# A change to a kernel

A Trainium2 kernel in Tile for eight cores. Each change is traced through the code before it is run; then its result is given, and at the end why.

## The inputs

From the reference program:

~~~python
D_MODEL = 1024
BATCH = 1
SEQ = 256
DEPTH = 2
CHUNK = 64
N_MIXERS = 2
LRU_WIDTH = D_MODEL
LRU_BLOCKS = 8
LRU_BLOCK = LRU_WIDTH // LRU_BLOCKS
CONV_WIDTH = 4
LRU_C = 8.0
FOX_HEADS = 16
FOX_HEAD_DIM = D_MODEL // FOX_HEADS
Q_BLOCK = 2 * CHUNK
D_FF = 7 * D_MODEL // 2
N_EXPERTS = 8
TOP_K = 2
RMS_EPS = 1e-6
N_LRU = (DEPTH + 1) // 2
N_FOX = DEPTH // 2
N_DENSE = (DEPTH + 1) // 2
N_MOE = DEPTH // 2
kernel_name = "hybrid_rglru_fox_moe_trunk"
_drawn_inputs = setup_float32
def setup_float32(seed: int = 0) -> dict:
    key = jax.random.key(0)
    ks = jax.random.split(key, 24)
    f32 = jnp.float32
    nrm = lambda k, shape, s: jax.random.normal(k, shape, f32) * s
    D = D_MODEL
    u = jax.random.uniform(ks[8], (N_LRU, LRU_WIDTH), f32, minval=0.9, maxval=0.999)
    a0 = u ** (1.0 / LRU_C)
    log_lambda = jnp.log(a0) - jnp.log1p(-a0)
    return {
        "x": nrm(ks[0], (BATCH, SEQ, D), 1.0),
        "norm_mix": 1.0 + nrm(ks[1], (DEPTH, D), 0.01),
        "norm_ffn": 1.0 + nrm(ks[2], (DEPTH, D), 0.01),
        "lru_w_in": nrm(ks[3], (N_LRU, D, 2 * LRU_WIDTH), D ** -0.5),
        "lru_conv_w": nrm(ks[4], (N_LRU, CONV_WIDTH, LRU_WIDTH), CONV_WIDTH ** -0.5),
        "lru_conv_b": nrm(ks[5], (N_LRU, LRU_WIDTH), 0.01),
        "lru_w_a": nrm(ks[6], (N_LRU, LRU_BLOCKS, LRU_BLOCK, LRU_BLOCK), LRU_BLOCK ** -0.5),
        "lru_b_a": nrm(ks[7], (N_LRU, LRU_WIDTH), 0.01),
        "lru_w_x": nrm(ks[9], (N_LRU, LRU_BLOCKS, LRU_BLOCK, LRU_BLOCK), LRU_BLOCK ** -0.5),
        "lru_b_x": nrm(ks[10], (N_LRU, LRU_WIDTH), 0.01),
        "lru_log_lambda": log_lambda,
        "lru_w_out": nrm(ks[11], (N_LRU, LRU_WIDTH, D), LRU_WIDTH ** -0.5),
        "fox_w_in": nrm(ks[12], (N_FOX, D, 4 * D + FOX_HEADS), D ** -0.5),
        "fox_b_f": jax.random.uniform(ks[13], (N_FOX, FOX_HEADS), f32, minval=1.0, maxval=6.0),
        "fox_q_gain": 1.0 + nrm(ks[14], (N_FOX, FOX_HEAD_DIM), 0.01),
        "fox_k_gain": 1.0 + nrm(ks[15], (N_FOX, FOX_HEAD_DIM), 0.01),
        "fox_w_out": nrm(ks[16], (N_FOX, D, D), D ** -0.5),
        "ffn_w_gate": nrm(ks[17], (N_DENSE, D, D_FF), D ** -0.5),
        "ffn_w_up": nrm(ks[18], (N_DENSE, D, D_FF), D ** -0.5),
        "ffn_w_down": nrm(ks[19], (N_DENSE, D_FF, D), D_FF ** -0.5),
        "moe_router": nrm(ks[20], (N_MOE, D, N_EXPERTS), D ** -0.5),
        "moe_w_gate": nrm(ks[21], (N_MOE, N_EXPERTS, D, D_FF), D ** -0.5),
        "moe_w_up": nrm(ks[22], (N_MOE, N_EXPERTS, D, D_FF), D ** -0.5),
        "moe_w_down": nrm(ks[23], (N_MOE, N_EXPERTS, D_FF, D), D_FF ** -0.5),
    }
def setup_float32(seed=0):
    import zlib
    import numpy as np
    out = dict(_drawn_inputs(seed))
    spreads = {}
    factors = {'lru_b_a': 8.0, 'lru_b_x': 4.031, 'fox_q_gain': 4.012, 'fox_k_gain': 4.042}
    for name, (base, spread) in spreads.items():
        noise = np.random.default_rng([zlib.crc32(name.encode()), seed]).standard_normal(out[name].shape)
        drawn = base * np.exp(spread * noise) if base else spread * noise
        out[name] = __import__('jax').numpy.asarray(drawn.astype(out[name].dtype))
    for name, factor in factors.items():
        out[name] = (out[name] * factor).astype(out[name].dtype)
    return out
def setup_inputs():
    return {k: jnp.asarray(v).astype(jnp.bfloat16) for k, v in setup_float32(0).items()}
~~~

## The kernel

This version passes the check below. Parts that the changes do not touch are left out, as marked.

~~~python
from concourse import mybir
from concourse.masks import make_identity
import concourse.bass as bass
import concourse.dve_ops as dve_ops
BF = mybir.dt.bfloat16
F32 = mybir.dt.float32
HF = mybir.dt.float16
ACTF = mybir.ActivationFunctionType
ALU = mybir.AluOpType
AX = mybir.AxisListType
ALLC = ("core_a", "core_b", "hbm")
G = [list(range(8))]
EPS = 1e-6
NEG = -1.0e30
def input_shard_spec():
    return {
        "norm_ffn": (None, ALLC),
        "lru_conv_w": (None, None, ALLC),
        "lru_conv_b": (None, ALLC),
        "lru_w_a": (None, ALLC, None, None),
        "lru_b_a": (None, ALLC),
        "lru_w_x": (None, ALLC, None, None),
# ... lines 23 to 34 left out
def kernel(tc, ins, outs):
    nc = tc.nc
    S, D, FF, E = 256, 1024, 448, 8
    FT, FP = 4, 112
    bulk_dmas = []
    def bulk(out, in_, depth=4):
        i = nc.sync.dma_start(out=out, in_=in_)
        if len(bulk_dmas) >= depth:
            tc.add_manual_dep(i.ins, bulk_dmas[-depth].ins.name,
                              mybir.DependencyInfo(mybir.DependencyClass.Sync, mybir.DependencyReason.DATA),
                              reason="keep the DMA queue short")
        bulk_dmas.append(i)
        return i
# ... lines 48 to 53 left out
    ):
# ... lines 55 to 61 left out
        NOSYNC = mybir.DependencyInfo(mybir.DependencyClass.NoSync, mybir.DependencyReason.DATA)
        def act(*args, **kw):
            i = nc.scalar.activation(*args, **kw)
            if act_state["pending"] is not None:
                tc.add_manual_dep(i.ins, act_state["pending"].ins.name, NOSYNC, reason="table set")
                act_state["pending"] = None
            act_state["last"] = i
            return i
        def table(name):
            p = nc.scalar.preload_act_table_set(name)
            if act_state["last"] is not None:
                tc.add_manual_dep(p.ins, act_state["last"].ins.name, NOSYNC, reason="table set")
            act_state["pending"] = p
        def order(first, second):
            tc.add_manual_dep(second.ins, first.ins.name, NOSYNC, reason="order on one engine")
        LNEXP = "natural_log_exp_and_others"
        table(LNEXP)
        class ap:
            @staticmethod
            def tile(shape, dt, name, tag=None):
                n = mybir.dt.size(dt)
                for d in shape[1:]:
                    n *= d
                if n <= 512 or name.endswith("_r") or name == "x0s" or name == "dgc":
                    return ap0.tile(shape, dt, name=name, tag=tag or name)
                if n <= 1056:
                    return p1k.tile(shape, dt, name=name, tag="t1k")
                if n <= 2048:
                    return p2k.tile(shape, dt, name=name, tag="t2k")
                return p4k.tile(shape, dt, name=name, tag="t4k")
        def bank(name, dt=F32, n=512):
            return pp.tile([128, n], dt, name=name, tag="b")
        one128 = cp.tile([128, 128], BF, name="one128")
        nc.vector.memset(one128[:], 1.0)
        ident = cp.tile([128, 128], BF, name="ident")
        make_identity(nc, ident[:])
        xt = ap.tile([128, 2, D], BF, name="xt")
        prm0 = ap0.tile([16, 128], BF, name="prm0")
        prma = ap0.tile([5, 128], BF, name="prma")
        prmb = ap0.tile([4, 128], BF, name="prmb")
        prm2 = ap0.tile([4, 128], BF, name="prm2")
        lam = ap0.tile([128, 1], BF, name="lam")
        nc.scalar.dma_start(out=prm0[:], in_=ins["norm_mix"][:, :].rearrange("l (k p) -> (l k) p", p=128))
        for n, eng in ((0, nc.sync), (1, nc.scalar)):
            eng.dma_start(out=xt[:, n], in_=ins["x"][0][n * 128 : n * 128 + 128, :])
        pid = nc.sync.partition_id()
        pid_s = nc.scalar.partition_id()
        nc.gpsimd.dma_start(out=lam[:], in_=ins["lru_log_lambda"][0:1, :].rearrange("o p -> p o"))
        nc.gpsimd.dma_start(out=prma[0:4, :], in_=ins["lru_conv_w"][0])
        nc.gpsimd.dma_start(out=prma[4:5, :], in_=ins["lru_conv_b"][:, :])
        w_in = wp.tile([128, 8, 2, 128], BF, name="w_in")
        for j in (1, 0):
            for hk in range(2):
                nc.sync.dma_start(
                    out=w_in[:, hk * 4 : hk * 4 + 4, j, :],
                    in_=ins["lru_w_in"][0][:, bass.ds(pid * 128 + j * D, 128)].rearrange("(k p) c -> p k c", p=128)[:, hk * 4 : hk * 4 + 4])
# ... lines 118 to 120 left out
        w_a = wp.tile([128, 2, 128], BF, name="w_a")
        nc.sync.dma_start(out=w_a[:, 0, :], in_=ins["lru_w_a"][0, 0])
        nc.sync.dma_start(out=w_a[:, 1, :], in_=ins["lru_w_x"][0, 0])
        wo1 = wp.tile([128, 8, 128], BF, name="wo1")
        for hk in range(2):
            bulk(wo1[:, hk * 4 : hk * 4 + 4], ins["lru_w_out"][0].rearrange("(k p) c -> p k c", p=128)[:, hk * 4 : hk * 4 + 4])
        nc.sync.dma_start(out=prm2[0:1, :], in_=ins["norm_mix"][1:2, bass.ds(pid * 128, 128)])
        bf2 = ap0.tile([128, 2], BF, name="bf2")
        nc.sync.dma_start(out=bf2[:], in_=ins["fox_b_f"][:, bass.ds(pid * 2, 2)].broadcast_to([128, 2]))
        wf16 = ap0.tile([128, 16], BF, name="wf16")
        nc.sync.dma_start(out=wf16[:], in_=ins["fox_w_in"][0][bass.ds(pid * 128, 128), 4 * D : 4 * D + 16])
        wf = fp.tile([128, 8, 2, FF], BF, name="wf")
        for a, nm in ((0, "ffn_w_gate"), (1, "ffn_w_up")):
            for hk in range(4):
                bulk(wf[:, hk * 2 : hk * 2 + 2, a, :],
                     ins[nm][0].rearrange("(k p) f -> p k f", p=128)[:, hk * 2 : hk * 2 + 2, :])
        wfd = fp.tile([FP, FT, D], BF, name="wfd")
        for hk in range(4):
            bulk(wfd[:, hk, :], ins["ffn_w_down"][0][hk * FP : hk * FP + FP, :])
        for r, nm in ((1, "fox_q_gain"), (2, "fox_k_gain")):
            for h in range(2):
                nc.gpsimd.dma_start(out=prm2[r : r + 1, h * 64 : h * 64 + 64], in_=ins[nm][:, :])
        wqkg = wp.tile([128, 8, 3, 128], BF, name="wqkg")
        wvf = wp.tile([128, 8, 128], BF, name="wvf")
        fw = ins["fox_w_in"][0]
        for j, blk in ((0, 0), (1, 1), (2, 3)):
            for hk in range(2):
                bulk(wqkg[:, hk * 4 : hk * 4 + 4, j, :],
                     fw[:, bass.ds(pid * 128 + blk * D, 128)].rearrange("(k p) c -> p k c", p=128)[:, hk * 4 : hk * 4 + 4])
        for hk in range(2):
            bulk(wvf[:, hk * 4 : hk * 4 + 4, 0:128],
                 fw[:, bass.ds(pid * 128 + 2 * D, 128)].rearrange("(k p) c -> p k c", p=128)[:, hk * 4 : hk * 4 + 4])
        wo2 = wp.tile([128, 8, 128], BF, name="wo2")
        for hk in range(2):
            bulk(wo2[:, hk * 4 : hk * 4 + 4], ins["fox_w_out"][0].rearrange("(k p) c -> p k c", p=128)[:, hk * 4 : hk * 4 + 4])
        wr = ap0.tile([128, E], BF, name="wr")
        nc.gpsimd.dma_start(out=wr[:], in_=ins["moe_router"][0])
        gbc = ap0.tile([128, 128], BF, name="gbc")
        bones = ap0.tile([128, 128], F32, name="bones")
        nc.vector.memset(bones[:], 0.0)
        for h in range(2):
            nc.vector.memset(bones[h * 64 : h * 64 + 64, h * 64 : h * 64 + 64], 1.0 / 64)
        ucum = ap0.tile([128, 2, S], BF, name="ucum")
        nc.gpsimd.memset(ucum[:], -1.0)
        for n in range(2):
            nc.gpsimd.affine_select(out=ucum[:, n, :], in_=ucum[:, n, :], pattern=[[1, S]], compare_op=ALU.is_ge,
                                    fill=0.0, base=-128 * n, channel_multiplier=-1)
        cmask = ap0.tile([128, 128], BF, name="cmask")
        nc.gpsimd.memset(cmask[:], 0.0)
        nc.gpsimd.affine_select(out=cmask[:], in_=cmask[:], pattern=[[-1, 128]], compare_op=ALU.is_ge,
                                fill=NEG, base=0, channel_multiplier=1)
        ustr = cp.tile([128, 128], BF, name="ustr")
        nc.gpsimd.memset(ustr[:], 1.0)
        nc.gpsimd.affine_select(out=ustr[:], in_=ustr[:], pattern=[[1, 128]], compare_op=ALU.is_gt,
                                fill=0.0, base=0, channel_multiplier=-1)
        iot = cp.tile([128, 512], HF, name="iot")
        nc.gpsimd.iota(iot[:], pattern=[[1, 512]], base=0, channel_multiplier=0, allow_small_or_imprecise_dtypes=True)
        ones1 = ap0.tile([128, 1], F32, name="ones1")
        nc.vector.memset(ones1[:], 1.0)
        identf = cp.tile([128, 128], F32, name="identf")
        idf_i = nc.vector.tensor_copy(identf[:], ident[:])
        epst = cp.tile([128, 1], F32, name="epst")
        nc.vector.memset(epst[:], EPS)
        tiny = ap0.tile([128, 1], F32, name="tiny")
        nc.vector.memset(tiny[:], 1e-30)
        WB = 2 * 7168 + 8192
        EXP = (1, 2, 3, 4, 5, 6, 7, 0)
        def load_expert(pool, e, off):
            w = pool.tile([128, 8, 2, FF], BF, name="wgu%d" % e, offset=off)
            wd = pool.tile([128, FT, D], BF, name="wd%d" % e, offset=off + 14336)
            for a, nm in ((0, "moe_w_gate"), (1, "moe_w_up")):
                for hk in range(4):
                    bulk(w[:, hk * 2 : hk * 2 + 2, a, :],
                         ins[nm][0, EXP[e]].rearrange("(k p) f -> p k f", p=128)[:, hk * 2 : hk * 2 + 2, :])
            if e < 4:
                nc.gpsimd.memset(wd[0:64, 3, :], 0.0)
            src = ins["moe_w_down"][0, EXP[e]]
            for hk in range(3):
                bulk(wd[:, hk, :], src[hk * 128 : hk * 128 + 128, :])
            bulk(wd[64:128, 3, :], src[384:448, :])
            return w, wd
        experts = [load_expert(ma, e, e * WB) for e in range(4)]
        def allgather(name, mine, small=None, parts=2):
            every = ap.tile([128, 8, S], mine.dtype, name=name)
            shared = [every[:]]
            if small is not None:
                sev = ap.tile([128, 8, parts], F32, name=name + "_ss")
                shared.append(sev[:])
            with tc.collective(replica_groups=G, shared_outs=shared, sems=len(shared)) as cc:
                inc = cc.remote_dma_broadcast_einops(every[:], mine, remote_sem=cc.sems[0], repeat="R p f -> S p R f")
                if small is not None:
                    how = dict(repeat="R p f -> S p R f") if parts == 2 else dict(rearrange="R p S f -> S p R f")
                    inc2 = cc.remote_dma_broadcast_einops(sev[:], small, remote_sem=cc.sems[1], **how)
                cc.wait_inc(cc.sems[0], inc, acquire=[every[:]])
                if small is not None:
                    cc.wait_inc(cc.sems[1], inc2, acquire=[sev[:]])
            if small is None:
                return every
            return every, sev
        def local_ss(xr, name, xg=None, wfc=None):
            sq = ap.tile([128, S], F32, name=name + "_sq")
            act(sq[:], xr, ACTF.Square)
            ps = bank(name + "_lss")
            for n in range(2):
                nc.tensor.matmul(ps[:, n : n + 1], lhsT=sq[:, n * 128 : n * 128 + 128], rhs=ones1[:], start=True, stop=True)
            if xg is None:
                o = ap.tile([128, 2], F32, name=name + "_lso")
                nc.vector.tensor_copy(o[:], ps[:, 0:2])
                return o
            pf = bank(name + "_pf")
            for n in range(2):
                nc.tensor.matmul(pf[:, n * 16 : n * 16 + 16], lhsT=xg[:, n * 128 : n * 128 + 128], rhs=wfc[:], start=True, stop=True)
            o = ap.tile([128, 8, 6], F32, name=name + "_lso")
            nc.vector.tensor_copy(o[:, :, 2:6].rearrange("p c (n h) -> p c n h", n=2),
                                  pf[:, 0:32].rearrange("p (n c h) -> p c n h", n=2, c=8))
            nc.vector.tensor_copy(o[:, :, 0:2], ps[:, 0:2].unsqueeze(1).broadcast_to([128, 8, 2]))
            return o
        def rstd(ss, name, after=None):
            rt = ap.tile([128, 2], F32, name=name + "_rt")
            ln = ap.tile([128, 2], F32, name=name + "_lnt")
            act(ln[:], ss, ACTF.Ln, bias=epst[:], scale=1.0 / D)
            act(rt[:], ln[:], ACTF.Exp, scale=-0.5)
            rb = ap.tile([128, 2, 128], F32, name=name + "_rb")
            i = nc.vector.tensor_copy(rb[:], rt[:].unsqueeze(2).broadcast_to([128, 2, 128]))
            if after is not None:
                order(after, i)
            return rt, rb
        def spread(rb, name):
            ps = bank(name + "_rsp")
            for n in range(2):
                nc.tensor.transpose(ps[:, n * 128 : n * 128 + 128], rb[:, n], identf[:])
            rs = ap.tile([128, S], F32, name=name + "_rs")
            nc.scalar.copy(rs[:], ps[:, 0:S])
            return rs
        def total(sev, name):
            ss = ap.tile([128, sev.shape[-1]], F32, name=name + "_sst")
            nc.vector.tensor_reduce(ss[:], sev[:].rearrange("p r n -> p n r"), AX.X, ALU.add)
            return ss[:]
        def finish(name, ps, resid, residg, g, wfc=None):
            xg = ap.tile([128, S], HF, name=name + "_g")
            nc.vector.scalar_tensor_tensor(xg[:], ps, g, residg[:], ALU.mult, ALU.add)
            xr = ap.tile([128, S], F32, name=name + "_r")
            nc.vector.tensor_tensor(xr[:], ps, resid[:], ALU.add)
            warm(bank(name + "_wm"), 6, xg[:])
            return xg, local_ss(xr[:], name, None if wfc is None else xg, wfc), xr
        def scaled(x, g, name):
            o = ap.tile([128, S], F32, name=name + "_r")
            nc.gpsimd.tensor_scalar(o[:], x[:], g, None, ALU.mult)
            return o
        def warm(b, n, src, w=None, after=None):
            for _ in range(n):
                i = nc.tensor.matmul(b[:, 0 : src.shape[-1]], lhsT=one128[:] if w is None else w, rhs=src, start=True, stop=True)
                if after is not None:
                    order(after, i)
        sp = ap.tile([128, 8], F32, name="sp")
# ... lines 276 to 279 left out
        ss0 = ap.tile([128, 2], F32, name="ss0")
        for n in range(2):
            junk = p2k.tile([128, D], BF, name="junk", tag="t2k")
            act(junk[:], xt[:, n], ACTF.Square, accum_out=ss0[:, n : n + 1])
        xT = ap.tile([128, 8, S], HF, name="xT")
# ... lines 285 to 289 left out
        gm = ap.tile([128, 16], F32, name="gm")
# ... lines 291 to 296 left out
        def scale_x(n, k0, k1):
            return nc.vector.tensor_tensor(xT[:, k0:k1, n * 128 : n * 128 + 128],
                                           tp[n][:].rearrange("p (k t) -> p k t", k=8)[:, k0:k1, :],
                                           gm[:, k0:k1].unsqueeze(2).broadcast_to([128, k1 - k0, 128]), ALU.mult)
# ... lines 301 to 313 left out
        xbs = ap.tile([128, S], F32, name="xbs")
        xbs_i = act(xbs[:], xb[:, 0:S], ACTF.Copy)
        table("exp_and_others")
        pva = cp.tile([128, 6], F32, name="pva")
        nc.vector.tensor_copy(pva[:, 0:5], pps[:, 16:21])
        dgc = ap.tile([128, 4, 128], BF, name="dgc")
# ... lines 320 to 326 left out
        xpad = ap.tile([128, S + 4], HF, name="xpad", tag="xpad")
# ... lines 328 to 335 left out
        pv = cp.tile([128, 4], F32, name="pv")
        xcb = ap.tile([128, S], HF, name="xcb")
# ... lines 338 to 343 left out
        hb = ap.tile([128, 2], F32, name="hb")
# ... lines 345 to 350 left out
        yy = ap.tile([128, S], F32, name="yy")
        rsv = ap.tile([128, S], F32, name="rsv")
# ... lines 353 to 355 left out
        y2 = ap.tile([128, S], F32, name="y2")
# ... lines 357 to 359 left out
        th = ap.tile([128, 2, S], F32, name="th")
        for j in range(2):
            act(th[:, j], gp[:, j * S : j * S + S], ACTF.Tanh, bias=hb[:, j : j + 1], scale=0.5)
        tl = ap.tile([128, S], F32, name="tl")
        act(tl[:], th[:, 0], ACTF.Tanh, bias=psp4, scale=psp4)
        aa = ap.tile([128, S], F32, name="aa")
        act(aa[:], th[:, 0], ACTF.Exp, bias=nsp4, scale=nsp4)
        gy = ap.tile([128, S], F32, name="gy")
        act(gy[:], y2[:], ACTF.Tanh, scale=0.7978845608028654)
        table(LNEXP)
        gx = ap.tile([128, S], F32, name="gx")
        nc.vector.scalar_tensor_tensor(gx[:], th[:, 1], 1.0, xcb[:], ALU.add, ALU.mult)
        lv = ap.tile([128, S], F32, name="lv")
        nc.vector.tensor_tensor(lv[:], aa[:], aa[:], ALU.mult)
        nc.vector.scalar_tensor_tensor(lv[:], lv[:], 1.0, tl[:], ALU.add, ALU.mult)
        l1 = ap.tile([128, S], F32, name="l1")
        act(l1[:], lv[:], ACTF.Ln, bias=tiny[:])
        ml = ap.tile([128, S], F32, name="ml")
        ml_i = act(ml[:], l1[:], ACTF.Exp, scale=0.5)
        nc.vector.scalar_tensor_tensor(gy[:], gy[:], 1.0, yy[:], ALU.add, ALU.mult)
        bb = ap.tile([128, S], F32, name="bb")
# ... lines 381 to 384 left out
        hs = ap.tile([128, S], F32, name="hs")
        nc.vector.tensor_tensor_scan(hs[:], aa[:], bb[:], 0.0, ALU.mult, ALU.add)
        g1 = ap.tile([128, S], HF, name="g1")
        nc.vector.tensor_tensor(g1[:], hs[:], gy[:], ALU.mult)
        g1a = allgather("g1a", g1[:])
        x0s = ap.tile([128, S], F32, name="x0s")
# ... lines 391 to 393 left out
        x0g = ap.tile([128, S], F32, name="x0g_r")
        x0_i = act(x0g[:], x0s[:], ACTF.Copy, scale=g_ffn0)
        def out_proj(name, w, acts, resid, residg, g, src):
            ps = bank(name + "_ps")
            warm(ps, 10, src)
            for k in range(8):
                act_state["op"] = nc.tensor.matmul(ps[:, 0:S], lhsT=w[:, k, :], rhs=acts[:, k], start=(k == 0), stop=(k == 7))
            return finish(name, ps[:, 0:S], resid, residg, g)
# ... lines 402 to 405 left out
        pv2 = ap.tile([128, 4], F32, name="pv2")
        p2_i = nc.scalar.copy(pv2[:, 0:3], pps[:, 32:35])
        order(x0_i, p2_i)
        sel = ap0.tile([4, 128], BF, name="sel")
# ... lines 410 to 414 left out
        qg = ap.tile([128, 1], F32, name="qg")
# ... lines 416 to 430 left out
        af = ap.tile([FP, FT, S], HF, name="af")
        rs1b = rs1[0:FP].unsqueeze(1).broadcast_to([FP, 2, S])
        for hj in range(2):
            z = ap.tile([FP, 2, S], F32, name="z", tag="z%d" % hj)
            nc.vector.tensor_tensor(z[:], gps[hj][0:FP].rearrange("p (j t) -> p j t", j=2), rs1b, ALU.mult)
            sg = ap.tile([FP, 2, S], F32, name="sg", tag="sg%d" % hj)
# ... lines 437 to 439 left out
        def two_d(ap_):
            return ap_.rearrange("p (a t) -> p a t", a=2)
        def rs_partials(name, banks, resid, residg, g, wfc):
            snd = ap.tile([128, 8, S], HF, name=name + "_snd")
            for i, b in enumerate(banks):
                dst = snd[:, 2 * i : 2 * i + 2].rearrange("p a t -> p (a t)")
                if i % 2 == 0:
                    nc.vector.tensor_copy(dst, b[:])
                else:
                    nc.scalar.copy(dst, b[:])
            rcv = ap.tile([128, 8, S], HF, name=name + "_rcv")
# ... lines 451 to 470 left out
        wrf = ap0.tile([128, E], F32, name="wrf")
        nc.gpsimd.tensor_scalar(wrf[:], wr[:], g_ffn1, None, ALU.mult)
        qz = ap.tile([128, 2, S], HF, name="qz", tag="qz")
        nc.gpsimd.memset(qz[:], 0.0)
        vz = ap.tile([128, 2, 2, 128], HF, name="vz", tag="vz")
# ... lines 476 to 484 left out
        ev = ap.tile([128, 2], F32, name="ev")
        nc.vector.tensor_scalar(ev[:], ss2, EPS / D, EPS * EPS, ALU.mult, ALU.add)
        evb = ap.tile([128, 2, 128], BF, name="evb")
        nc.vector.tensor_copy(evb[:], ev[:].unsqueeze(2).broadcast_to([128, 2, 128]))
        rt, rb2 = rstd(ss2, "n2")
        fz = ap.tile([128, 2, 2], F32, name="fz")
        for n in range(2):
            nc.vector.scalar_tensor_tensor(fz[:, n], ssf[:, 2 + n * 2 : 4 + n * 2], rt[:, n : n + 1], bf2[:], ALU.mult, ALU.add)
        fa = ap.tile([128, 4], F32, name="fa")
        fzf = fz[:].rearrange("p a b -> p (a b)")
        nc.vector.scalar_tensor_tensor(fa[:], fzf, -1.0, fzf, ALU.mult, ALU.min)
        fe = ap.tile([128, 4], F32, name="fe")
        act(fe[:], fa[:], ACTF.Exp)
        fl = ap.tile([128, 4], F32, name="fl")
        act(fl[:], fe[:], ACTF.Ln, bias=1.0)
        lf = ap.tile([128, 4], F32, name="lf")
        nc.vector.scalar_tensor_tensor(lf[:], fzf, 0.0, fl[:], ALU.min, ALU.subtract)
        lfb = ap.tile([128, 4, 128], HF, name="lfb")
        nc.vector.tensor_copy(lfb[:], lf[:].unsqueeze(2).broadcast_to([128, 4, 128]))
        nrm = {}
        for nm, b in (("k", kp), ("q", qp)):
            sq_ = ap.tile([128, S], F32, name=nm + "sq")
# ... lines 507 to 513 left out
        for nm in ("k", "q"):
            ln_ = ap.tile([128, S], F32, name=nm + "ln")
            act(ln_[:], nrm[nm][:, 0:S], ACTF.Ln)
            rr[nm] = ap.tile([128, S], F32, name=nm + "rr")
# ... lines 518 to 528 left out
        kn = ap.tile([128, S], HF, name="kn")
        nc.vector.scalar_tensor_tensor(kn[:], kp[:, 0:S], pv2[:, 2:3], rr["k"][:], ALU.mult, ALU.mult)
        for h in range(2):
            r = slice(h * 64, h * 64 + 64)
            nc.vector.scalar_tensor_tensor(qz[r, h], qp[r, 0:S], qg[r], rr["q"][r], ALU.mult, ALU.mult)
        for qb in range(2):
# ... lines 535 to 549 left out
        pr = ap.tile([128, 2, 2, S], HF, name="pr")
        mx = ap.tile([128, 2, 2], F32, name="mx")
        sm = ap.tile([128, 2, 2], F32, name="sm")
        dg = ap.tile([128, 2, 2, 128], HF, name="dg")
# ... lines 554 to 563 left out
        gs = ap.tile([128, S], F32, name="gs")
        gs_i = nc.vector.tensor_tensor(gs[:], gT[:, 0:S], rs2[:], ALU.mult)
        for qb in range(2):
            rsm = ap.tile([128, 2], F32, name="rsm", tag="rsm%d" % qb)
# ... lines 568 to 570 left out
        gth = ap.tile([128, S], F32, name="gth")
        act(gth[:], gs[:], ACTF.Tanh, scale=0.5)
        pT = ap.tile([128, 6, 128], HF, name="pT")
        ptp = [bank("ptp0"), bank("ptp1")]
        slots = [(0, 0, 0), (0, 1, 0), (1, 0, 0), (1, 0, 1), (1, 1, 0), (1, 1, 1)]
        for i, (qb, h, kb) in enumerate(slots):
            b = ptp[0] if i < 2 else ptp[1]
            ii = i if i < 2 else i - 2
            nc.tensor.matmul(b[:, ii * 128 : ii * 128 + 128], lhsT=pr[:, qb, h, kb * 128 : kb * 128 + 128], rhs=dg[:, qb, h], start=True, stop=True)
        nc.vector.tensor_copy(pT[:, 0:2].rearrange("p a b -> p (a b)"), ptp[0][:, 0:256])
# ... lines 581 to 587 left out
        og = ap.tile([128, S], HF, name="og")
# ... lines 589 to 596 left out
        x3T = ap.tile([128, S], F32, name="x3T")
        nc.vector.tensor_tensor(x3T[:], psT[:, 0:S], x2s[:], ALU.add)
        sq3 = ap.tile([128, S], F32, name="sq3")
        act(sq3[:], x3T[:], ACTF.Square)
        lps, pst, sps = bank("lps"), bank("pst"), bank("sps")
        for n in range(2):
            t = slice(n * 128, n * 128 + 128)
            nc.tensor.matmul(lps[:, n * 8 : n * 8 + 8], lhsT=x3T[:, t], rhs=wrf[:], start=True, stop=True)
        for n in range(2):
            nc.tensor.transpose(pst[:, n * 128 : n * 128 + 128], x3T[:, n * 128 : n * 128 + 128], identf[:])
        for n in range(2):
            t = slice(n * 128, n * 128 + 128)
            nc.tensor.matmul(sps[:, n : n + 1], lhsT=sq3[:, t], rhs=ones1[:], start=True, stop=True)
        lsm = ap0.tile([128, 2, 8], F32, name="lsm")
        nc.vector.tensor_copy(lsm[:].rearrange("p n e -> p (n e)"), lps[:, 0:16])
        pstv = pst[:, 0:S].rearrange("p (n d) -> p n d", n=2)
        x3g = ap0.tile([128, 2, 128], BF, name="x3g")
        nc.vector.tensor_tensor(x3g[:], pstv, gbc[:].unsqueeze(1).broadcast_to([128, 2, 128]), ALU.mult)
        ssm = ap0.tile([128, 2], F32, name="ssm")
        nc.vector.tensor_copy(ssm[:], sps[:, 0:2])
        x3t = cp.tile([128, 2, 128], F32, name="x3t")
        nc.scalar.copy(x3t[:], pstv)
        x3a = cp.tile([128, 8, 2, 128], BF, name="x3a")
        l3a = cp.tile([128, 8, 2, 8], F32, name="l3a")
        s3a = cp.tile([128, 8, 2], F32, name="s3a")
        with tc.collective(replica_groups=G, shared_outs=[l3a[:], s3a[:], x3a[:]], sems=3) as cc:
# ... lines 623 to 627 left out
            cc.wait_inc(cc.sems[2], inc3, acquire=[x3a[:]])
        mbk = [bank("mb%d" % i) for i in range(8)]
        for i in (0, 1, 2, 3, 6, 7):
            nc.tensor.matmul(mbk[i][:], lhsT=ident[:], rhs=iot[:], start=True, stop=True)
        warm(mbk[1], 4, iot[:, 0:512])
        lgs = cp.tile([128, 2, 8], F32, name="lgs")
        nc.vector.tensor_reduce(lgs[:], l3a[:].rearrange("p r n c -> p n c r"), AX.X, ALU.add)
        m8 = cp.tile([128, 2, 8], F32, name="m8")
        i8 = cp.tile([128, 2, 8], mybir.dt.uint32, name="i8")
# ... lines 637 to 639 left out
        i8f = cp.tile([128, 2, 2], F32, name="i8f")
        nc.vector.tensor_copy(i8f[:], i8[:, :, 0:2])
        M12 = cp.tile([128, 2, 2, 8], F32, name="M12")
        nc.vector.tensor_tensor(M12[:].rearrange("p n s e -> p (n s) e"), iot[:, 0:8].unsqueeze(1).broadcast_to([128, 4, 8]),
                                i8f[:].rearrange("p n s -> p (n s)").unsqueeze(2).broadcast_to([128, 4, 8]), ALU.is_equal)
        M = cp.tile([128, 2, 8], BF, name="M")
        nc.vector.tensor_tensor(M[:], M12[:, :, 0], M12[:, :, 1], ALU.add)
        rps = mbk[5]
        nc.tensor.matmul(rps[:, 16:24], lhsT=one128[:], rhs=M[:, 0], start=True, stop=False)
        nc.tensor.matmul(rps[:, 16:24], lhsT=one128[:], rhs=M[:, 1], start=False, stop=True)
# ... lines 650 to 652 left out
        ss3 = cp.tile([128, 2], F32, name="ss3")
        nc.vector.tensor_reduce(ss3[:], s3a[:].rearrange("p r n -> p n r"), AX.X, ALU.add)
        lnt3 = cp.tile([128, 2], F32, name="lnt3")
        act(lnt3[:], ss3[:], ACTF.Ln, bias=epst[:], scale=1.0 / D)
        rt3 = cp.tile([128, 2], F32, name="rt3")
        act(rt3[:], lnt3[:], ACTF.Exp, scale=-0.5)
        dv = cp.tile([128, 2], F32, name="dv")
        th2 = cp.tile([128, 2], F32, name="th2")
# ... lines 661 to 664 left out
        no = cp.tile([128, 2, 8], F32, name="no")
        incl = cp.tile([128, 8], F32, name="incl")
        noi = cp.tile([1, 20], mybir.dt.int32, name="noi")
# ... lines 668 to 672 left out
        noi_i = nc.vector.tensor_copy(noi[:, 0:16], no[0:1].rearrange("p a b -> p (a b)"))
        warm(mbk[0], 5, iot[:, 0:512], after=rps_i)
        rk = cp.tile([128, 2, 8], F32, name="rk")
        rk_i = nc.vector.tensor_copy(rk[:].rearrange("p a b -> p (a b)"), rps[:, 0:16])
        order(noi_i, rk_i)
        rkp = cp.tile([128, 2, 8], F32, name="rkp")
# ... lines 679 to 682 left out
        def load_regs(key):
            eng = engs[key]
            raw[key] = [eng.alloc_register("r%s%d" % (key, i)) for i in range(20)]
            return eng.load(raw[key], noi[0:1, 0:20])
        s1, s2 = {"t": {}, "v": {}, "s": {}}, {"v": {}, "s": {}}
        def set_shapes(key, quad):
            eng, rg = engs[key], raw[key]
            one, half, pair = rg[16], rg[17], rg[18]
            es = range(quad * 4, quad * 4 + 4)
            out = []
            if key != "t":
                for e in es:
                    s2[key][e] = eng.shape_register(8 + e)
                out.append(eng.move_shape([s2[key][e] for e in es], [[(one, rg[EXP[e]]), (half, pair), (one, one), (one, one)] for e in es]))
            if True:
                for e in es:
                    s1[key][e] = eng.shape_register(e)
                out.append(eng.move_shape([s1[key][e] for e in es], [[(one, rg[EXP[e]]), (one, one), (one, one), (one, one)] for e in es]))
            return out
        s3 = {}
        def set_pack_shape(key):
            eng, rg = engs[key], raw[key]
            s3[key] = eng.shape_register(16)
            eng.move_shape([s3[key]], [[(rg[16], rg[EXP[7]]), (rg[19], rg[18]), (rg[16], rg[16]), (rg[16], rg[16])]])
        def offset(key, e):
            return engs[key].snap(raw[key][8 + EXP[e]], min_val=0, max_val=512)
        load_regs("t")
        early.close()
        with tc.sbuf_pool(name="moeb", bufs=1, reuse_waits="tile") as mb:
            experts += [load_expert(mb, e, (e - 4) * WB) for e in range(4, 8)]
            ypk = ma.tile([128, 8, 768], BF, name="ypk", offset=0)
            Pes, hgs = [None] * 8, [None] * 8
            ams = [None] * 8
            BIG = 3.3895e38
            def onehot(e, after=None):
                Pe = cp.tile([128, 2, S], BF, name="Pe", tag="Pe%d" % (e % 2))
                for n in range(2):
                    o, i = Pe[:, n], iot[:, 0:S]
                    if e >= 2:
                        o, i = o.shape_from_register(s1["v"][e]), i.shape_from_register(s1["v"][e])
                    pe_i = nc.vector.tensor_scalar(o, i, rkp[:, n, EXP[e] : EXP[e] + 1], rt3[:, n : n + 1], ALU.is_equal, ALU.mult)
                    if after is not None:
                        order(after, pe_i)
                Pes[e] = Pe
                return pe_i
            def gather(e, part):
                if part == 0:
                    hgs[e] = cp.tile([128, 8, S], BF, name="hg", tag="hg%d" % (e % 2))
                hg = hgs[e]
                for i in (2 * part, 2 * part + 1):
                    b = mbk[i % 2]
                    for kk in range(2):
                        k = 2 * i + kk
                        for n in range(2):
                            g_i = nc.tensor.matmul(b[:, kk * S : kk * S + S].shape_from_register(s1["t"][e]), lhsT=x3a[:, k, n, :],
                                             rhs=Pes[e][:, n, :].shape_from_register(s1["t"][e]), start=(n == 0), stop=(n == 1))
                    dst = hg[:, 2 * i : 2 * i + 2]
                    if i % 2 == 0:
                        hg_i = nc.vector.tensor_copy(dst.shape_from_register(s2["v"][e]), two_d(b[:]).shape_from_register(s2["v"][e]))
                    else:
                        act(dst.shape_from_register(s2["s"][e]), two_d(b[:]).shape_from_register(s2["s"][e]), ACTF.Copy)
                return hg_i
            FO = (0, 128, 256, 320)
            def gate_up(e, hj):
                w = experts[e][0]
                if hj == 0:
                    ams[e] = cp.tile([128, FT, S], BF, name="am", tag="am%d" % (e % 2))
                am = ams[e]
                gpt, upt = mbk[2 + hj * 2], mbk[3 + hj * 2]
                for dst, a in ((gpt, 0), (upt, 1)):
                    for jj in range(2):
                        f0 = FO[hj * 2 + jj]
                        for k in range(8):
                            nc.tensor.matmul(dst[:, jj * S : jj * S + S].shape_from_register(s1["t"][e]), lhsT=w[:, k, a, f0 : f0 + 128],
                                             rhs=hgs[e][:, k, :].shape_from_register(s1["t"][e]), start=(k == 0), stop=(k == 7))
                sg = cp.tile([128, 2, S], BF, name="msg", tag="msg%d" % hj)
                act(sg[:].shape_from_register(s2["s"][e]), two_d(gpt[:]).shape_from_register(s2["s"][e]), ACTF.Silu)
                for jj in range(2):
                    nc.vector.custom_op(dve_ops.TENSOR_MUL_SAT, out=am[:, hj * 2 + jj].shape_from_register(s1["v"][e]),
                                        in0=upt[:, jj * S : jj * S + S].shape_from_register(s1["v"][e]),
                                        in1=sg[:, jj].shape_from_register(s1["v"][e]), s0=BIG, s1=-BIG)
            offs = {}
            def down(e, part):
                wd = experts[e][1]
                if part == 0:
                    offs[e] = (offset("v", e), offset("s", e))
                for i in (2 * part, 2 * part + 1):
                    b = mbk[(6 if e < 6 or part == 0 else 0) + i % 2]
                    for a in range(2):
                        dt = 2 * i + a
                        for j in range(FT):
                            nc.tensor.matmul(b[:, a * S : a * S + S].shape_from_register(s1["t"][e]), lhsT=wd[:, j, dt * 128 : dt * 128 + 128],
                                             rhs=ams[e][:, j, :].shape_from_register(s1["t"][e]), start=(j == 0), stop=(j == FT - 1))
                    pack(e, i, b)
            def down_last(e):
                wd = experts[e][1]
                bs = [mbk[i] for i in (6, 7, 2, 3)]
                for js in ((0, 1), (2,), (3,)):
                    for i in range(4):
                        for a in range(2):
                            dt = 2 * i + a
                            for j in js:
                                nc.tensor.matmul(bs[i][:, a * S : a * S + S].shape_from_register(s1["t"][e]),
                                                 lhsT=wd[:, j, dt * 128 : dt * 128 + 128],
                                                 rhs=ams[e][:, j, :].shape_from_register(s1["t"][e]),
                                                 start=(j == 0 and a == 0), stop=(j == FT - 1 and a == 1), skip_group_check=True)
                        if js[0] == 3:
                            dst, src = ypk[:, 2 * i : 2 * i + 2, 0:S], two_d(bs[i][:])
                            if i % 2 == 0:
                                nc.vector.tensor_copy(dst.shape_from_register(s3["v"]), src.shape_from_register(s2["v"][e]))
                            else:
                                act(dst.shape_from_register(s3["s"]), src.shape_from_register(s2["s"][e]), ACTF.Copy)
            def pack(e, i, b):
                if i % 2 == 0:
                    nc.vector.tensor_copy(ypk[:, 2 * i : 2 * i + 2, bass.ds(offs[e][0], S)], two_d(b[:]))
                else:
                    nc.scalar.copy(ypk[:, 2 * i : 2 * i + 2, bass.ds(offs[e][1], S)], two_d(b[:]))
            CT = cp.tile([128, 2, 512], BF, name="CT")
            ct2 = cp.tile([128, 512], BF, name="ct2", tag="ct2")
            x3hs = []
            C = cp.tile([128, 4, S], BF, name="C")
            def combine_weights(after):
                t21 = cp.tile([128, 2], F32, name="t21")
                t21_i = nc.vector.tensor_scalar(t21[:], th2[:], 1.0, None, ALU.add)
                w12 = cp.tile([128, 2, 2], F32, name="w12")
                nc.vector.reciprocal(w12[:, :, 0], t21[:])
                nc.vector.tensor_tensor(w12[:, :, 1], w12[:, :, 0], th2[:], ALU.mult)
                sl = cp.tile([128, 2, 8], F32, name="sl")
                order(after, t21_i)
                sl_i = nc.vector.tensor_tensor(sl[:], rk[:], no[:, 1:2].broadcast_to([128, 2, 8]), ALU.add)
                order(after, sl_i)
                slm = cp.tile([128, 2, 2, 8], F32, name="slm")
                nc.vector.tensor_tensor(slm[:], M12[:], sl[:].unsqueeze(2).broadcast_to([128, 2, 2, 8]), ALU.mult)
                s12 = cp.tile([128, 2, 2], F32, name="s12")
                nc.vector.tensor_reduce(s12[:], slm[:], AX.X, ALU.add)
                for n in range(2):
                    nc.gpsimd.tensor_scalar(CT[:, n], iot[:], s12[:, n, 0:1], w12[:, n, 0:1], ALU.is_equal, ALU.mult)
                    nc.gpsimd.tensor_scalar(ct2[:], iot[:], s12[:, n, 1:2], w12[:, n, 1:2], ALU.is_equal, ALU.mult)
                    ct_i = nc.gpsimd.tensor_tensor(CT[:, n], CT[:, n], ct2[:], ALU.add)
                x3h = cp.tile([128, 2, 2, 128], BF, name="x3h", tag="ct2")
                x3hs.append(x3h)
                order(ct_i, nc.gpsimd.tensor_copy(x3h[:, 0], x3t[:]))
                nc.gpsimd.tensor_tensor(x3h[:, 1], x3t[:], x3h[:, 0], ALU.subtract)
                for e in range(4, 8):
                    order(ct_i, nc.gpsimd.memset(experts[e][1][0:64, 3, :], 0.0))
            def combine_matrix():
                for i in range(2):
                    b = mbk[i]
                    for a in range(2):
                        for n in range(2):
                            sb = 2 * i + a
                            nc.tensor.matmul(b[:, a * S + n * 128 : a * S + n * 128 + 128], lhsT=CT[:, n, sb * 128 : sb * 128 + 128], rhs=ident[:],
                                             start=True, stop=True)
                    dst = C[:, 2 * i : 2 * i + 2].rearrange("p a b -> p (a b)")
                    if i == 0:
                        nc.vector.tensor_copy(dst, b[:])
                    else:
                        nc.scalar.copy(dst, b[:])
            pe0_i = onehot(0)
            order(pe0_i, load_regs("v"))
            load_regs("s")
            for quad in range(2):
                for key in ("t", "v", "s"):
                    set_shapes(key, quad)
            gather(0, 0)
            hg_i = gather(0, 1)
            pe1_i = onehot(1, after=hg_i)
            combine_weights(pe1_i)
            set_pack_shape("v")
            set_pack_shape("s")
            for e in range(8):
                if e == 0:
                    gate_up(e, 0)
                if e == 7:
                    combine_matrix()
                if e < 7:
                    gather(e + 1, 0)
                if e > 0:
                    gate_up(e, 0)
                if e > 0:
                    down(e - 1, 0)
                if e < 7:
                    gather(e + 1, 1)
                if e < 6:
                    onehot(e + 2)
                if e == 7:
                    down(6, 1)
                gate_up(e, 1)
                if 0 < e < 7:
                    down(e - 1, 1)
            rcv = [ma.tile([128, 8, 128], BF, name="rcv%d" % h, offset=WB + h * 2048) for h in range(4)]
            tsp, fps = [mbk[6], mbk[7], mbk[4], mbk[5]], [mbk[0], mbk[1]]
            with tc.collective(replica_groups=G, shared_outs=[t[:] for t in rcv], sems=4) as cc:
                incs = {}
                for h in (2, 3, 0, 1):
                    if h == 0:
                        down_last(7)
                    incs[h] = cc.remote_dma_broadcast_einops(rcv[h][:], ypk[:, :, h * 128 : h * 128 + 128], remote_sem=cc.sems[h],
                                                             rearrange="R p S f -> S p R f")
                for h in (2, 3, 0, 1):
                    cc.wait_inc(cc.sems[h], incs[h], acquire=[rcv[h][:]])
            tsb = cp.tile([128, 4, 128], BF, name="tsb", tag="msg0")
            def slot_sum(sb):
                b = tsp[sb][:, 0:128]
                for r in range(8):
                    i = nc.tensor.matmul(b, lhsT=rcv[sb][:, r, :], rhs=ident[:], start=(r == 0), stop=(r == 7))
                if sb % 2 == 0:
                    nc.scalar.copy(tsb[:, sb], b)
                else:
                    nc.vector.tensor_copy(tsb[:, sb], b)
                return i
            def to_tokens(sb, after=None):
                for n in range(2):
                    i = nc.tensor.matmul(fps[n][:, 0:128], lhsT=C[:, sb, n * 128 : n * 128 + 128], rhs=tsb[:, sb, :],
                                     start=False, stop=(sb == 1), skip_group_check=True)
                    if after is not None:
                        order(after, i)
            for n in range(2):
                for c in range(2):
                    nc.tensor.matmul(fps[n][:, 0:128], lhsT=ident[:], rhs=x3hs[0][:, c, n], start=(c == 0), stop=False, skip_group_check=True)
            slot_sum(2)
            slot_sum(3)
            to_tokens(2)
            i = slot_sum(0)
            to_tokens(3, after=i)
            slot_sum(1)
            to_tokens(0)
            to_tokens(1)
            yo = [cp.tile([128, 128], BF, name="yo%d" % n) for n in range(2)]
            nc.vector.tensor_copy(yo[0][:], fps[0][:, 0:128])
            nc.scalar.copy(yo[1][:], fps[1][:, 0:128])
            ya = [ma.tile([128, 8, 128], BF, name="ya%d" % n, offset=2 * WB + n * 2048) for n in range(2)]
            quarters = [(n, slice(h * 64, h * 64 + 64)) for n in range(2) for h in range(2)]
            with tc.collective(replica_groups=G, shared_outs=[ya[n][q] for n, q in quarters], sems=4) as cc:
                incs = [cc.remote_dma_broadcast_einops(ya[n][q], yo[n][q, :], remote_sem=sem, repeat="R p d -> S p R d")
                        for (n, q), sem in zip(quarters, cc.sems)]
                for (n, q), sem, inc in zip(quarters, cc.sems, incs):
                    cc.wait_inc(sem, inc, acquire=[ya[n][q]])
            for eng, n, q in ((nc.sync, 0, slice(0, 128)), (nc.scalar, 1, slice(0, 64)), (nc.sync, 1, slice(64, 128))):
                eng.dma_start(out=outs[0][0][n * 128 + q.start : n * 128 + q.stop, :], in_=ya[n][q].rearrange("p r d -> p (r d)"))
~~~

## The check

Each version is built for the chip and then run in the instruction-level simulator with its race detector on. The run must end, and the outputs must be finite and agree with the reference within bounds. A version can fail by a data race, a semaphore race, a deadlock, NaN or inf, wrong values, a read of memory that it has not written, or a refusal by the build. The simulator fills memory that was never written with NaN and refuses most reads of bytes that still belong to an earlier tile. Tile gives a tile its slot at its first write; tiles of one tag take their slots in the order in which the code first writes them, while other ready work may be reordered; a deadlock over slots is found when the kernel is built. The race detector takes semaphore waits and drains, with what follows from them, as order. Queue order serves between TensorE's matmuls and transposes, except in the row-tile case below; on another engine it does not order a compute instruction's write after an earlier compute instruction's read, whatever the distance. It also counts as data races, when nothing orders them, two engines on one PSUM bank and 32-partition quadrant, reads included; two matmuls from different row tiles of one tiling mode into one bank and quadrant; and two Pool instructions in which different Q7 cores both read or both write the same 16 partitions, the cores being counted from each operand's start partition. A wait on an engine's compute instruction covers its earlier compute instructions. Most reads of SBUF or PSUM bytes last written under another tensor's name are refused, padding included.

## Change 1, to the kernel above

~~~diff
--- before.py
+++ after.py
@@ -197,7 +197,9 @@
             src = ins["moe_w_down"][0, EXP[e]]
             for hk in range(3):
                 bulk(wd[:, hk, :], src[hk * 128 : hk * 128 + 128, :])
-            bulk(wd[64:128, 3, :], src[384:448, :])
+            for c in range(2 if e == 7 else 1):
+                cs = slice(c * 512, c * 512 + 512) if e == 7 else slice(0, D)
+                bulk(wd[64:128, 3, cs], src[384:448, cs])
             return w, wd
         experts = [load_expert(ma, e, e * WB) for e in range(4)]
         def allgather(name, mine, small=None, parts=2):
@@ -767,7 +769,7 @@
                 if part == 0:
                     offs[e] = (offset("v", e), offset("s", e))
                 for i in (2 * part, 2 * part + 1):
-                    b = mbk[(6 if e < 6 or part == 0 else 0) + i % 2]
+                    b = mbk[(6 if e < 6 or part == 0 else 4) + i % 2]
                     for a in range(2):
                         dt = 2 * i + a
                         for j in range(FT):
@@ -857,16 +859,17 @@
                     combine_matrix()
                 if e < 7:
                     gather(e + 1, 0)
+                if e == 7:
+                    down(6, 0)
+                    down(6, 1)
                 if e > 0:
                     gate_up(e, 0)
-                if e > 0:
+                if 0 < e < 7:
                     down(e - 1, 0)
                 if e < 7:
                     gather(e + 1, 1)
                 if e < 6:
                     onehot(e + 2)
-                if e == 7:
-                    down(6, 1)
                 gate_up(e, 1)
                 if 0 < e < 7:
                     down(e - 1, 1)
@@ -918,5 +921,5 @@
                         for (n, q), sem in zip(quarters, cc.sems)]
                 for (n, q), sem, inc in zip(quarters, cc.sems, incs):
                     cc.wait_inc(sem, inc, acquire=[ya[n][q]])
-            for eng, n, q in ((nc.sync, 0, slice(0, 128)), (nc.scalar, 1, slice(0, 64)), (nc.sync, 1, slice(64, 128))):
+            for eng, n, q in ((nc.sync, 0, slice(0, 64)), (nc.scalar, 0, slice(64, 128)), (nc.sync, 1, slice(0, 64)), (nc.scalar, 1, slice(64, 128))):
                 eng.dma_start(out=outs[0][0][n * 128 + q.start : n * 128 + q.stop, :], in_=ya[n][q].rearrange("p r d -> p (r d)"))
~~~

### Trace

1. The diff, hunk by hunk.
 - `load_expert`: for `e == 7` the last `wd[64:128, 3, :]` load becomes two `bulk` DMAs, columns 0:512 and 512:1024.
 - `down`: for `e == 6, part == 1` the bank base goes from 0 to 4, so `i = 2, 3` use `mbk[4]` and `mbk[5]`.
 - Expert loop: at `e == 7`, `down(6, 0)` and `down(6, 1)` come before `gate_up(7, 0)`; the old calls go.
 - Output: four DMAs of 64 rows on sync and scalar instead of three.

2. Does the split load leave a hole? For e=7, c=0 writes 0:512 and c=1 writes 512:1024, from `src[384:448, cs]`, 64 rows into 64 partitions. For other e, `range(1)` with `slice(0, D)` is the old transfer. Partitions 0:64 of chunk 3 come from the `memset` in `combine_weights`, disjoint from both. `bulk` gains one entry, and its manual dependency still points four DMAs back, to an earlier instruction. Covered.

3. Are the operands of `down(6, ...)` ready at its new place? `ams[6]` is written by `gate_up(6, 0)` and `gate_up(6, 1)` in trip e=6. `gate_up(7, 0)` takes tag `am1`, expert 6 has `am0`, so the slots differ. `offs[6]` is set by part 0, called just before part 1. `down(5, 1)` ran at the end of trip 6, so packs stay in the order 5, 6. Trips e=1..6 still run `down(e - 1, 0)` under `0 < e < 7`; e=0 ran none before and runs none now. No cycle of waits appears.

4. Bank use at trip e=7: `combine_matrix` 0 and 1; `down(6, 0)` 6 and 7; `down(6, 1)` 4 and 5; `gate_up(7, 0)` 2 and 3; `gate_up(7, 1)` 4 and 5; `down_last` 6, 7, 2, 3. Reuse of 4 and 5 comes after Silu and `TENSOR_MUL_SAT` of `gate_up(6, 1)`; Tile tracks those accesses on the same tiles and makes the semaphores. The later `gate_up(7, 1)` must wait for the packs in the same way. No conflict here.

5. What does `pack` read, and who wrote it? In `down` each matmul writes `b[:, a * S : a * S + S].shape_from_register(s1["t"][e])`, where s1 is `(one, rg[EXP[e]])`: only as many columns as expert EXP[6]=7 has tokens. `pack` reads `two_d(b[:])` without a shape register: all 512 columns, two halves of 256. With 256 tokens and top 2 there are 512 slots over 8 experts, 64 on average, so typically around 190 columns of each half are not written by this `down`. They must have been written before, under the name of that bank.

6. For the old banks the line is `for i in (0, 1, 2, 3, 6, 7): nc.tensor.matmul(mbk[i][:], lhsT=ident[:], rhs=iot[:], ...)`: all 512 columns of 0, 1, 6 and 7 get finite values. `mbk[4]` and `mbk[5]` are not in that list.

7. Can other printed writers fill banks 4 and 5? `gate_up(e, 1)` writes `gpt = mbk[4]`, `upt = mbk[5]` for e=0..6, again through `s1["t"][e]`, so at most the largest count of those experts in each half. Its readers use `s2`/`s1` shapes, which is why no fill was needed. `rps = mbk[5]` is written at 16:24, and `rk` reads 0:16, filled by unseen lines; these are the low columns. `warm` goes to `mbk[1]` and `mbk[0]`. `slot_sum` on 4 and 5 comes later. Lines 637 to 639, 650 to 652, 661 to 664, 668 to 672 and 679 to 682 are left out; nothing printed shows a full fill there. To cover the gap, some expert among EXP 1..7 would need all 256 tokens, since `pack` reads columns up to 255 of each half.

8. The read therefore touches columns above the largest count that were never written under `mbk[4]` or `mbk[5]`. All `bank()` tiles share tag `b`, so these bytes held earlier tiles such as `lps`-like banks or were never written. Would the values matter? Expert 7's tail runs past the packed slots into ypk columns from 512 on, which are not sent (`h * 128` ends at 512). That saves the output, yet the read itself remains: `nc.vector.tensor_copy(ypk[...], two_d(b[:]))` for i=2 and the `nc.scalar.copy` for i=3.

9. Output DMAs: rows 0:64, 64:128, 128:192, 192:256 each once, read from `ya[n][q]`, whose quarters are acquired by `wait_inc`. Complete.

10. Forecast: one fault stands, met on every schedule at `pack(6, 2, mbk[4])`: full-width read of a bank only partly written. A refused read of unwritten or earlier-tile bytes comes before any NaN reaches an output.

Verdict before the run: it reads memory that it has not written, or goes out of bounds (chance of passing: 4 in 100).

### Result

The version read memory that it had not written, or went out of bounds.

~~~text
concourse.bass_interp.WorkerFailure: Worker process crashed during simulation: 1 (exit code 1), 2 (exit code 1), 3 (exit code 1), 4 (exit code 1), 5 (exit code 1), 6 (exit code 1), 7 (exit code 1), 8 (exit code 1)
Worker 1 raised RuntimeError: Attempt to read data for psum tensor mb4_970 (id: 47) accessed memory that's potentially conflicting with
- fu_517 (line 93, id: 16)
- pst_939 (line 93, id: 41)
~~~

## Trying a fix

Steps 5 to 8 found it: the refused tensor `mb4_970` (id 47) is `mbk[4]`; `fu_517` (id 16) and `pst_939` (id 41), both line 93, are earlier tiles on its bytes. Banks 4 and 5 need the full-width fill that the other six get.

~~~diff
--- before.py
+++ after.py
@@ -630,5 +630,5 @@
             cc.wait_inc(cc.sems[2], inc3, acquire=[x3a[:]])
         mbk = [bank("mb%d" % i) for i in range(8)]
-        for i in (0, 1, 2, 3, 6, 7):
+        for i in (0, 1, 2, 3, 6, 7, 5, 4):
             nc.tensor.matmul(mbk[i][:], lhsT=ident[:], rhs=iot[:], start=True, stop=True)
         warm(mbk[1], 4, iot[:, 0:512])
~~~

Both halves of `mbk[4]` and `mbk[5]` then hold finite values under their own names before `pack` reads them. Later matmuls with `start=True` replace the fill where results belong. Listing 5 before 4 likely keeps the first-write order. The new risk is an earlier slot claim: a left-out bank tile first written in between would find no slot, though the message names none. The moved `down` calls and split DMAs traced clean. Chance of passing: 88 in 100.

The patched version passed the check.

The run confirms that filling `mbk[4]` and `mbk[5]` over all 512 columns closes the refused read; the patched version was not run on a chip. The patch removes the refused read and keeps the whole change. It gives the tail columns a writer under the bank's own name, but `pack` still copies them without use. If the unprinted offsets run cumulatively, no tail value is sent before or after the patch, so the patch then only quiets the check. It gives up the later first write of both banks, which now wait there for their slots' earlier users, and adds two matmuls. The forecast's remarks on first-write order and an in-between bank tile guess at left-out lines. No other place needs mending.

## Why change 1 failed

The deciding rule is the check's: most reads of bytes last written under another tile's name are refused, these copies included, whether or not the values reach an output. Before the change, `down(6, 1)` used banks 0 and 1, and the full-width fill with `rhs=iot[:]` had given every column there a writer under the bank's own name.

On a chip the tails would be stale values. The passing `pack` already copies leftover tails; expert 7's land from `ypk` column 512 on, if the unprinted offsets run cumulatively, and only 4 × 128 = 512 columns are sent. Likely only the checker objects (not run).

The trace in hindsight. Steps 5 to 7 decided it, and they hold. Step 4 lists `down_last`, which is called after the loop, under trip e=7. Step 7 named the left-out lines, so absence of a full fill there was an inference; the message settles it for `mb4`, and no run tested `mbk[5]` without the fill. Step 8's claim that the tail starts at column 512 rests on unprinted offset lines and stays open. The split load of step 2, the moved calls of step 3 and the four output DMAs of step 9 are all kept in the patched version, so they pass the check.

To carry over. When a change moves work to another PSUM bank, compare the columns read with the columns written there under that tile's name, and see whether the fill that covered the old bank also covers the new one.
